# A change to a kernel

A Trainium2 kernel in raw Bass. Each change is traced through the code before it is run; then its result is given, and at the end why.

## The inputs

From the reference program:

~~~python
D_MODEL = 1024
BATCH = 1
SEQ = 512
DEPTH = 2
N_EVEN = (DEPTH + 1) // 2
N_ODD = DEPTH // 2
D_FF = 2816
MIX_WIDTH = D_MODEL
HALF = MIX_WIDTH // 2
CONV_WIDTH = 4
RG_WIDTH = HALF
RG_BLOCKS = 8
RG_BLK = RG_WIDTH // RG_BLOCKS
RG_C = 8.0
ML_HEADS = 4
ML_DH = HALF // ML_HEADS
ML_CHUNK = 64
ML_NORM_EPS = 1e-6
RK_WIDTH = HALF
RK_HEADS = 8
RK_DH = RK_WIDTH // RK_HEADS
RK_DECAY_LORA = 32
RK_A_LORA = 32
RK_G_LORA = 64
RK_NORM_EPS = 64e-5
GLA_HEADS = 4
GLA_DK = 64
GLA_DV = HALF // GLA_HEADS
GLA_GATE_LORA = 16
GLA_TAU = 16.0
GLA_CHUNK = 64
GLA_NORM_EPS = 1e-5
DEEPNORM_ALPHA = (2.0 * DEPTH) ** 0.25
DEEPNORM_BETA = (8.0 * DEPTH) ** -0.25
LN_EPS = 1e-5
EVEN_SIZES = (RG_WIDTH, RG_WIDTH, 2 * HALF, HALF, HALF, 2 * ML_HEADS)
EVEN_IN = sum(EVEN_SIZES)
RK_SIZES = (RK_WIDTH, RK_WIDTH, RK_WIDTH, RK_DECAY_LORA, RK_A_LORA, RK_G_LORA)
RK_IN = sum(RK_SIZES)
GLA_SIZES = (GLA_HEADS * GLA_DK, GLA_HEADS * GLA_DK, HALF, GLA_GATE_LORA, HALF)
GRID_W = 64
NA_KH = 8
def setup_inputs(seed=0):
    out = dict(first_inputs(seed))
    for name, value in second_inputs(seed + 1).items():
        if name != "x":
            out[name + "_2"] = value
    return out
def setup_inputs(seed=0):
    import zlib
    import numpy as np
    out = dict(_drawn_inputs(seed))
    spreads = {}
    factors = {'mem_norm_g_2': 2.716}
    for name, (base, spread) in spreads.items():
        noise = np.random.default_rng([zlib.crc32(name.encode()), seed]).standard_normal(out[name].shape)
        drawn = base * np.exp(spread * noise) if base else spread * noise
        out[name] = __import__('jax').numpy.asarray(drawn.astype(out[name].dtype))
    for name, factor in factors.items():
        out[name] = (out[name] * factor).astype(out[name].dtype)
    return out
~~~

## The kernel

This version passes the check below. Parts that the changes do not touch are left out, as marked.

~~~python
from contextlib import ExitStack, nullcontext
import numpy as np
import concourse.bass as bass
from concourse import mybir
from dataclasses import dataclass
F32 = mybir.dt.float32
F32R = mybir.dt.float32r
ALU = mybir.AluOpType
ACT = mybir.ActivationFunctionType
AX_X = mybir.AxisListType.X
P = 128
S = 512
D = 1024
KT = D // P
DEPTH = 2
# ... lines 16 to 19 left out
LOG_EXP = "natural_log_exp_and_others"
# ... lines 21 to 34 left out
class Signal:
    def __init__(self, sem, base=PRIME):
        self.sem, self.base = sem, base
    def at(self, n):
        return self.base + n
# ... lines 40 to 62 left out
    at = 0
# ... lines 64 to 102 left out
MEMORY_AHEAD = 2
# ... lines 104 to 120 left out
    at, out = 0, {}
# ... lines 122 to 130 left out
        at = start[name]
# ... lines 132 to 164 left out
class Chain:
    def __init__(self, eng, sig):
        self.eng, self.sig, self.n = eng, sig, 0
# ... lines 168 to 171 left out
    def wait(self, n=None):
        self.eng.wait_ge(self.sig.sem, self.sig.at(self.n if n is None else n))
def constants():
    eye = np.eye(P, dtype=np.float32)
    half = np.kron(np.eye(2, dtype=np.float32), np.ones((64, 64), np.float32))
# ... lines 177 to 193 left out
def program(nc, t):
# ... lines 195 to 198 left out
    with ctx:
        def sb(name, shape, dt=F32, scope=ctx):
            return scope.enter_context(nc.sbuf_tensor(name, shape, dt))
        signals = {}
        def signal(name):
            if name not in signals:
                signals[name] = Signal(ctx.enter_context(nc.semaphore(name)))
            return signals[name]
# ... lines 207 to 223 left out
        bank = [two_banks[:, 0:S], two_banks[:, S:]]
        bank += [ctx.enter_context(nc.psum_tensor(f"bank{b}", [P, S], F32)) for b in range(2, 8)]
        const = {name: consts[:, n, :] if n < 2 else mixer_consts[:, n - 2, :] for n, name in enumerate(const_names)}
# ... lines 227 to 241 left out
        zsum_ready, mean_ready, centred = signal("zsum_ready"), signal("mean_ready"), signal("centred")
        lead_scaled, lead_shifted, var_ready = signal("lead_scaled"), signal("lead_shifted"), signal("var_ready")
        square_ready, square_used, scale_ready = signal("square_ready"), signal("square_used"), signal("scale_ready")
        scaled, x_ready, split_ready = signal("scaled"), signal("x_ready"), signal("split_ready")
        act_ready, product_ready, rounded = signal("act_ready"), signal("product_ready"), signal("rounded")
        rest_ready, z_ready = signal("rest_ready"), signal("z_ready")
        bank_free = [signal("bank_free0"), signal("bank_free1")]
        dve_chain, act_chain = signal("dve_chain"), signal("act_chain")
        gates_ready, decay_ready, inflow_ready, state_ready = (
            signal(n) for n in ("gates_ready", "decay_ready", "inflow_ready", "state_ready"))
        qk_ready, vt_ready, vt_psum, rows_ready, frame_ready, u_ready = (
            signal(n) for n in ("qk_ready", "vt_ready", "vt_psum", "rows_ready", "frame_ready", "u_ready"))
        score_ready, weight_arg, weight_ready, floor_ready, masked = (
            signal(n) for n in ("score_ready", "weight_arg", "weight_ready", "floor_ready", "masked"))
        attended, h_ready, y_ready, pair_ready = (signal(n) for n in ("attended", "h_ready", "y_ready", "pair_ready"))
        corner_ready, corner_psum, corner_copied = (signal(n) for n in ("corner_ready", "corner_psum", "corner_copied"))
        beside_ready = signal("beside_ready")
        mem_squared, mem_scaled, kv_used = signal("mem_squared"), signal("mem_scaled"), signal("kv_used")
        kv_values, kv_keys = signal("kv_values"), signal("kv_keys")
# ... lines 261 to 263 left out
        kv_kept = nc.dram_tensor("kv_kept", (DEPTH, 2, P, 512), F32, kind="Internal").ap()
        inverse_ready, upper_ready = signal("inverse_ready"), signal("upper_ready")
# ... lines 266 to 271 stand in the diff
        x_back = Signal(ctx.enter_context(nc.semaphore("x_back")), 0)
        gate_psum, branch_ready, o_rounded, o_ready = (signal(n) for n in ("gate_psum", "branch_ready", "o_rounded", "o_ready"))
        top_ready = signal("top_ready")
        block_hi, block_lo, block_used, block_sums = (signal(n) for n in ("block_hi", "block_lo", "block_used", "block_sums"))
        combined, first_copied = signal("combined"), signal("first_copied")
        t_raw, t_rounded, t_low = (signal(n) for n in ("t_raw", "t_rounded", "t_low"))
# ... lines 278 to 280 left out
        def end_stage(**counts):
            for name, n in counts.items():
                signals[name].advance(n)
            stage_no[0] += 1
        def half(n0, i, u):
# ... lines 286 to 321 left out
        def linear(pe, out, s, at, kts, hi, lo, first=True, last=True, group=True):
# ... lines 323 to 339 left out
        def stage_block(joined=False):
            if not joined:
                blocks.close()
                open_block[0] = blocks.enter_context(nc.Block())
            return nullcontext(open_block[0])
# ... lines 345 to 402 left out
        def lead_vector(dve, n0, third=CHUNK):
            nb = norm[0]
            def centre(t, k):
                x = X[:, k, halves[t]]
                dve.tensor_tensor(x, x, bank[7 - t][:, 0:HS], ALU.subtract).then_inc(lead_shifted.sem, 1)
# ... lines 408 to 541 left out
        def centre_vector(dve, n, scale, b, before=BEFORE, shift=SHIFT):
# ... lines 543 to 1271 left out
                def at(kb, *shape, rows=P, of=arena):
                    n = int(np.prod(shape))
                    ap = of[0:rows, kb * 256:kb * 256 + n]
                    return ap.rearrange("p (a b) -> p a b", b=shape[-1])
# ... lines 1276 to 1537 left out
        def mlstm(at, U, QK, O, VT, stack, picks, ucol):
# ... lines 1539 to 1557 left out
                    def scores(h):
                        pe.wait_ge(inflow_ready.sem, inflow_ready.at(ST * h))
                        for st in range(ST):
                            pe.matmul(score_at(st), QK[:, 4 + h, st * P:(st + 1) * P], QK[:, h, span(st)],
                                      start=True, stop=True).then_inc(score_ready.sem, 1)
# ... lines 1563 to 1621 left out
                    def factor(h):
                        r = rs[:, h % 2, :]
                        act.wait_ge(square_used.sem, square_used.at(h + 1))
                        act.wait_ge(y_ready.sem, y_ready.at(h - 1))
                        act.activation(r, bank[3][:, :], ACT.Ln, bias=col("eps_ml")).then_inc(scale_ready.sem, 1)
                        act.wait_ge(scale_ready.sem, scale_ready.at(2 * h + 1))
                        act.activation(r, r, ACT.Exp, scale=-0.5).then_inc(scale_ready.sem, 1)
# ... lines 1629 to 1726 left out
            end_stage(psum_ready=H4, score_ready=ST * H4, weight_arg=ST * H4, weight_ready=ST * H4, inflow_ready=ST * H4, floor_ready=H4,
                      masked=ST * H4, attended=H4, gates_ready=H4, decay_ready=2 * H4, h_ready=H4, den_ready=H4,
                      square_ready=H4, square_used=H4, scale_ready=2 * H4, y_ready=H4, rounded=H4, x_ready=4, rest_ready=H4,
                      split_ready=4, dve_chain=2 * H4)
        def odd_mixer(l):
            n0 = c_next[0]
            c_next[0] = n0 + ODD_TILES // 2
            with ExitStack() as scope:
                arena = sb("odd_arena", [P, 99 * 256], F32, scope)
                def at(kb, *shape, rows=P):
                    n = int(np.prod(shape))
                    ap = arena[0:rows, int(kb * 256):int(kb * 256) + n]
                    return ap if len(shape) == 1 else ap.rearrange("p (a b) -> p a b", b=shape[1])
                RK = at(0, 13, S)
                one_less = sb("rk_one_less", [P, 17], F32, scope)
                OG = at(56, 4, S)
                GO = at(64, 4, S)
                lora, scan_reset = stats[:, 0, :], stats[:, 1, :]
# ... lines 1745 to 1747 left out
        def gla(n0, at, RK, one_less, OG, lora, scan_reset):
            n = ODD_TILES // 2 - 2
            C, NB, H4 = 64, S // P, 4
            NC = S // C
# ... lines 1752 to 1756 left out
            K2 = at(52, 2, S)
            VT = at(72, NB, S)
            K2T = at(80, 2, S)
            ST = at(84, NC + 1, 2 * P)
# ... lines 1761 to 1767 left out
            with stage_block(True) as block:
# ... lines 1769 to 1779 left out
                def _(pe):
# ... lines 1781 to 1813 left out
                    def scores(bb):
                        if bb:
                            pe.wait_ge(masked.sem, masked.at(1))
                        else:
                            pe.wait_ge(decay_ready.sem, decay_ready.at(3))
                        for b in (2 * bb, 2 * bb + 1):
                            for h in range(H4):
                                f, k, tok = slice(64 * (h % 2), 64 * (h % 2) + 64), h // 2, slice(b * P, (b + 1) * P)
                                to = 256 * (b % 2) + P * k
                                mm = pe.matmul(bank[6 + h % 2][:, to:to + P], GK[f, k, tok], GQ[f, k, tok],
                                               start=True, stop=True)
                        mm.then_inc(score_ready.sem, 1)
                    def key_values(bb):
# ... lines 1827 to 1829 left out
                        for b in (2 * bb, 2 * bb + 1):
                            for c in range(2):
                                tok = slice(C * c, C * c + C)
                                for h in range(H4):
                                    f, k = slice(64 * (h % 2), 64 * (h % 2) + 64), h // 2
                                    src = 256 * (b % 2) + P * k + 64 * (h % 2)
# ... lines 1836 to 1931 left out
                def _(dve):
# ... lines 1933 to 1940 left out
                    def shift(j):
                        dve.wait_ge(chunk_used.sem, PRIME + n0 + j + 1)
                        for v in range(2):
# ... lines 1944 to 1949 left out
                            last = dve.scalar_tensor_tensor(
# ... lines 1951 to 1953 left out
                    def mask_scores(bb):
                        m = mask[:, :].bitcast(mybir.dt.uint32).unsqueeze(1).broadcast_to([P, 2, P])
                        dve.wait_ge(score_ready.sem, score_ready.at(bb + 1))
                        for b in (2 * bb, 2 * bb + 1):
                            for r in range(2):
                                src = bank[6 + r][:, 256 * (b % 2):256 * (b % 2) + 256]
# ... lines 1960 to 1962 left out
                    def states(bb):
                        dve.wait_ge(qk_ready.sem, qk_ready.at(bb + 1))
                        for c in range(4 * bb, 4 * bb + 4):
                            if c:
                                dve.wait_ge(state_ready.sem, state_ready.at(2 * c))
                            for k in range(2):
                                src = 256 * (c // 2 % 2) + P * k
# ... lines 1970 to 2018 left out
            end_stage(bank_free0=6, bank_free1=5, product_ready=1, psum_ready=1, vt_psum=NB + 2, decay_ready=3,
                      vt_ready=NB + 2, score_ready=2, qk_ready=2, masked=2, state_ready=2 * NC, attended=H4, act_chain=2,
                      gates_ready=5, frame_ready=2, dve_chain=2 + 13 + 3, **lead_counts())
        def rwkv(n0, at, RK, one_less, OG, GO, lora, reset):
            C, NB = 64, S // P
            NC = S // C
            kappa = float(np.exp(-0.5))
            KD, BI = at(26, 4, S), at(34, 4, S)
            BV = at(42, 4, S)
            last = at(54, 4, NC)
            masks = at(54.25, 3 * P + 32)
            strict, incl, low = masks[:, 0:P], masks[:, P:2 * P], masks[:, 2 * P:2 * P + 32]
# ... lines 2031 to 2038 stand in the diff
            spare = [x_spare[:, k:k + 2, :].rearrange("p a b -> p (a b)") for k in (0, 2, KT, KT + 2)]
            return [at(72, KT * P), at(88, KT * P), at(50, KT * P)] + spare
# ... lines 2041 to 2044 left out
        def kv_product(pe, at, mem, n, ks=range(KT)):
# ... lines 2046 to 2049 left out
            if kind == "k":
                for k in ks:
                    if n == 0:
                        pe.wait_ge(mem_scaled.sem, mem_scaled.at(k + 1))
# ... lines 2054 to 2063 left out
        def rwkv_features(n0, at, RK, one_less, KD, BI, BV, GO, last, masks, kappa, lora, reset):
            C = 64
# ... lines 2066 to 2069 left out
            CI = CUM
            NORM_BANK = (2, 3, 6, 7)
# ... lines 2072 to 2074 left out
            with stage_block() as block:
# ... lines 2076 to 2183 left out
                def _(dve):
                    ch = Chain(dve, dve_chain)
                    def early(k):
                        r, key, sq = RK[:, k, :], RK[:, 4 + k, :], bonus_in[k]
                        dve.wait_ge(square_used.sem, square_used.at(k + 1))
                        dve.tensor_scalar(RN[:, k, :], bank[NORM_BANK[k]][:, :], 1e-24, None, ALU.max).then_inc(scaled.sem, 1)
# ... lines 2190 to 2193 left out
                        dve.tensor_tensor(CP[:, k, :], CUM[:, k, :], LW[:, k, :], ALU.subtract).then_inc(frame_ready.sem, 1)
                        dve.wait_ge(rows_ready.sem, rows_ready.at(k + 1))
                        ch.add(dve.tensor_tensor(key, key, sq, ALU.mult))
                        ch.wait()
                        dve.scalar_tensor_tensor(out=sq, in0=r, scalar=col("rk_r_k", k), in1=key,
                                                 op0=ALU.mult, op1=ALU.mult).then_inc(product_ready.sem, 1)
# ... lines 2200 to 2206 stand in the diff
                        ch.add(dve.tensor_tensor(KD[:, k, :], RN[:, k, :], BI[:, k, :], ALU.mult))
                        ch.wait()
                        dve.tensor_tensor(BI[:, k, :], KD[:, k, :], A[:, k, :], ALU.mult).then_inc(h_ready.sem, 1)
                    def factors(k):
                        r, key, ci = RK[:, k, :], RK[:, 4 + k, :], CI[:, k, :]
                        dve.wait_ge(decay_ready.sem, decay_ready.at(k + 1))
                        dve.tensor_tensor(r, r, CE[:, k % 2, :], ALU.mult).then_inc(r_scaled.sem, 1)
# ... lines 2214 to 2220 stand in the diff
                        if k == 3:
                            c = n0 + 1
                            split_lo(dve, c - c % 2, 0, c % 2, CHUNK)
# ... lines 2224 to 2227 left out
                            factors(k - 1)
                        if k >= 2:
                            bonus(k - 2)
# ... lines 2231 to 2238 stand in the diff
            T = two_banks[:, :].rearrange("p (s t) -> p s t", t=C)
            prod = at(84, C * C)
            sq, rs = at(88, 2, S), at(92, 2, S)
            H4 = 4
            TB, TA = at(56, 32, C), LS
# ... lines 2244 to 2248 left out
            keys, values = at(94, DEPTH, 512), at(50, DEPTH, 512)
            corner = [stats[:, 1, :].rearrange("p (h s) -> p h s", s=C), at(96, 16, C)]
            def rows(c):
# ... lines 2252 to 2260 stand in the diff
                        load_kv_tile(sp, at, n)
                    sp.wait_ge(dve_chain.sem, dve_chain.at(1))
# ... lines 2263 to 2265 left out
                    for l in range(DEPTH):
                        sp.wait_ge(kv_values.sem, kv_values.at(l + 1))
                        sp.dma_start(kv_kept[l, 1], values[:, l, :]).then_inc(kv_stored, 16)
                    sp.wait_ge(kv_used.sem, kv_used.at(KV - MEMORY_AHEAD))
                    c = c_next[0] + 1
                    fetch(sp, c - c % 2, 0, c % 2, CHUNK)
                    for l in range(DEPTH):
                        sp.wait_ge(kv_keys.sem, kv_keys.at(l + 1))
                        sp.dma_start(kv_kept[l, 0], keys[:, l, :]).then_inc(kv_stored, 16)
                @block.tensor
                def _(pe):
# ... lines 2277 to 2287 left out
                    def centre(h):
                        pe.wait_ge(centred.sem, centred.at(h))
                        pe.matmul(bank[5][:, :], const["centre_p"], OG[:, h, :], start=True, stop=True)\
                            .then_inc(mean_ready.sem, 1)
# ... lines 2292 to 2296 left out
                    def scores(out, r, n, c, left):
                        f = slice(64 * r, 64 * r + 64)
                        tok = [slice(n // 4 * P + C * q, n // 4 * P + C * q + C) for q in (c, c - left)]
                        return pe.matmul(out[rows(c), cells(n)], KD[f, n % 4, tok[0]], BI[f, n % 4, tok[1]],
                                         start=True, stop=True)
                    def diagonal(r, half):
                        for n in range(8 * half, 8 * half + 8):
                            for c in range(4):
                                mm = scores(bank[r], r, n, c, 0)
                        if half:
                            mm.then_inc(score_ready.sem, 1)
                    def beside(r):
                        for n in range(16):
                            for c in (1, 3):
                                mm = scores(bank[2 + r], r, n, c, 1)
                        mm.then_inc(beside_ready.sem, 1)
                    def corner_product(m):
                        for n in range(16 * m, 16 * m + 16):
                            for c in (0, 2):
                                mm = pe.matmul(bank[2 + m][rows(c), cells(n)], corner[n // 4 % 2][rows(c + 1), 4 * (n // 8) + n % 4, :],
                                               TB[rows(c + 1), n, :], start=True, stop=True)
                        mm.then_inc(corner_psum.sem, 1)
                    def corner_result(m):
                        pe.wait_ge(corner_copied.sem, corner_copied.at(m + 1))
                        for n in range(16 * m, 16 * m + 16):
                            for c in (0, 2):
# ... lines 2323 to 2341 stand in the diff
                    kv_product(pe, at, mem, 3)
                    pe.wait_ge(corner_ready.sem, corner_ready.at(2))
                    memory_mean()
                    pe.wait_ge(scale_ready.sem, scale_ready.at(2 * H4))
# ... lines 2346 to 2350 left out
                    pe.wait_ge(z_ready.sem, z_ready.at(1))
                    pe.wait_ge(inverse_ready.sem, inverse_ready.at(1))
# ... lines 2353 to 2361 stand in the diff
                    def centre(h):
                        act.wait_ge(mean_ready.sem, mean_ready.at(h + 1))
                        act.wait_ge(square_used.sem, square_used.at(h - 1))
                        act.activation(sq[:, h % 2, :], bank[5][:, :], ACT.Square).then_inc(square_ready.sem, 1)
                        act.activation(OG[:, h, :], bank[5][:, :], ACT.Copy).then_inc(centred.sem, 1)
                    def factor(h):
                        r = rs[:, h % 2, :]
                        act.wait_ge(square_used.sem, square_used.at(h + 1))
                        act.wait_ge(y_ready.sem, y_ready.at(h - 1))
                        act.activation(r, bank[6 + h % 2][:, :], ACT.Ln, bias=col("eps_gla")).then_inc(scale_ready.sem, 1)
                        act.wait_ge(scale_ready.sem, scale_ready.at(2 * h + 1))
                        act.activation(r, r, ACT.Exp, scale=-0.5).then_inc(scale_ready.sem, 1)
# ... lines 2374 to 2378 left out
                    def corners(r):
                        act.wait_ge(beside_ready.sem, beside_ready.at(r + 1))
                        for c in (1, 3):
                            ins = act.activation(corner[r][rows(c), :, :],
                                                 bank[2 + r][rows(c), :].rearrange("p (h s) -> p h s", s=C), ACT.Copy)
                        ins.then_inc(corner_ready.sem, 1)
                    def memory_squares():
                        act.wait_ge(mem_loaded, 64)
                        for ks, out in squares:
                            act.activation(out, out, ACT.Square).then_inc(mem_squared.sem, 1)
                    def memory_factor():
                        act.wait_ge(mean_ready.sem, mean_ready.at(H4 + 1))
                        act.wait_ge(y_ready.sem, y_ready.at(H4 - 1))
                        act.activation(mfac, bank[3][:, 0:M], ACT.Ln, bias=col("eps_rms")).then_inc(scale_ready.sem, 1)
                        act.wait_ge(scale_ready.sem, scale_ready.at(2 * H4 + 1))
                        act.activation(mfac, mfac, ACT.Exp, scale=-0.5).then_inc(scale_ready.sem, 1)
                    def memory_values(l):
                        for m in range(2):
                            ins = act.activation(values[:, l, m * M:(m + 1) * M], bank[5 + 2 * l][:, m * M:(m + 1) * M], ACT.Copy,
# ... lines 2398 to 2414 stand in the diff
                    factor(3)
                    gain(1)
# ... lines 2417 to 2421 left out
                    act.wait_ge(mean_ready.sem, mean_ready.at(H4 + 2))
                    act.activation(mcol, bank[3][:, M:M + 2], ACT.Copy).then_inc(z_ready.sem, 1)
                    act.wait_ge(z_ready.sem, z_ready.at(1))
                    act.wait_ge(kv_used.sem, kv_used.at(6 - MEMORY_AHEAD))
                    for l in range(DEPTH):
                        memory_values(l)
                    for m in range(2):
                        act.wait_ge(corner_psum.sem, corner_psum.at(m + 1))
                        for c in (0, 2):
# ... lines 2431 to 2441 stand in the diff
                        if h < H4:
                            pool.wait_ge(scale_ready.sem, scale_ready.at(2 * h + 2))
                            pool.tensor_tensor(OG[:, h, :], OG[:, h, :], rs[:, h % 2, :], ALU.mult).then_inc(rest_ready.sem, 1)
                            pool.wait_ge(rest_ready.sem, rest_ready.at(h + 1))
                            pool.tensor_tensor(OG[:, h, :], OG[:, h, :], GO[:, h, :], ALU.mult).then_inc(y_ready.sem, 1)
                        if h:
                            pool.wait_ge(rounded.sem, rounded.at(h))
# ... lines 2449 to 2454 stand in the diff
                    for r in range(2):
                        dve.wait_ge(score_ready.sem, score_ready.at(r + 1))
                        dve.tensor_tensor(LT.rearrange("p (b r k) s -> p b r k s", r=2, k=4)[:, :, r, :, :],
                                          bank[r][:, :].rearrange("p (b k s) -> p b k s", k=4, s=C),
                                          low.unsqueeze(1).unsqueeze(1).broadcast_to([P, NB, 4, C]), ALU.mult)                            .then_inc(masked.sem, 1)
                    dve.wait_ge(masked.sem, masked.at(2))
                    ch.add(dve.transpose(LS[:, :, :], LT[:, :, :].rearrange("p h s -> p s h")))
                    dve.wait_ge(columns_zero.sem, columns_zero.at(1))
# ... lines 2463 to 2472 left out
                    dve.wait_ge(pool_zero.sem, pool_zero.at(1))
                    dve.transpose(TB[:, :, :].rearrange("p h t -> p t h"), T[:, :, :].rearrange("p s t -> p t s"))\
                        .then_inc(inverse_ready.sem, 1)
                    dve.transpose(TA[:, :, :].rearrange("p h s -> p s h"), T[:, :, :]).then_inc(inverse_ready.sem, 1)
                    dve.wait_ge(inverse_ready.sem, inverse_ready.at(1))
                    for c in range(4):
                        dve.tensor_copy(BD[rows(c), :, rows(c % 2)], TB[rows(c), :, :])
                    dve.wait_ge(scale_ready.sem, scale_ready.at(2 * H4 + 2))
                    for l in range(DEPTH):
                        if l:
                            dve.wait_ge(corner_psum.sem, corner_psum.at(2))
                            dve.wait_ge(kv_used.sem, kv_used.at(KV - MEMORY_AHEAD))
# ... lines 2485 to 2498 stand in the diff
                return slice(64 * (h // 4), 64 * (h // 4) + 64), h % 4
            TURNS = (0, 4, 1, 5, 2, 6, 3, 7)
# ... lines 2501 to 2504 left out
            def rows(c):
                return slice(C * c, C * c + C)
            def wide_bank(b):
                return b[:, :].rearrange("p (k t) -> p k t", k=4)
            def cells(h):
                at = P * (h % 4) + 64 * (h // 4)
# ... lines 2511 to 2517 stand in the diff
                        tok = slice(b * P, (b + 1) * P)
                        lhs, lk, rhs, rk = ((RK, 4, KD, 0), (BI, 0, RK, 0), (RK, 4, RK, 0))[x]
                        for h in TURNS:
                            f, k = heads(h)
                            mm = pe.matmul(bank[2 * x + h // 4][:, (h % 4) * P:(h % 4) * P + P],
                                           lhs[f, lk + k, tok], rhs[f, rk + k, tok], start=True, stop=True)
                        mm.then_inc(score_ready.sem, 1)
# ... lines 2525 to 2531 left out
                    def gates(b, part):
                        for k in (2 * part, 2 * part + 1):
                            mm = pe.matmul(GATE[:, k * P:(k + 1) * P], lora[64:P, k * P:(k + 1) * P], RK[64:P, 12, tokens(b)],
# ... lines 2535 to 2537 left out
                    def turn(b, x):
                        if b > 1 and x == 0:
                            pe.wait_ge(scale_ready.sem, scale_ready.at(2 * b - 2))
                        elif b > 1 and x == 1:
                            pe.wait_ge(product_ready.sem, product_ready.at(b - 1))
                        tok = slice(b * P, (b + 1) * P)
                        if x == 2:
# ... lines 2545 to 2551 stand in the diff
                                mm = pe.matmul(out, RK[:, 8 + k, tok], half_centre, start=True, stop=True)
                            else:
                                mm = pe.transpose(out, (KD[:, k, tok], B2[:, k, :], K2[:, k, :])[x], ident)
                        mm.then_inc(vt_psum.sem, 1)
                    def before(b):
                        turn(b, 0)
                        scores(b, 0)
# ... lines 2559 to 2565 stand in the diff
                        scores(b, 2)
                        pe.wait_ge(masked.sem, masked.at(3 * b + 1))
                        pe.wait_ge(vt_ready.sem, vt_ready.at(4 * b + 4))
                        for h in TURNS:
                            mm = pe.matmul(bank[0][:, cells(h)], M[:, h, :], VT[:, cells(h)], start=True, stop=True)
                        mm.then_inc(attended.sem, 1)
                        pe.wait_ge(masked.sem, masked.at(3 * b + 2))
                        for h in TURNS:
                            f, k = heads(h)
                            for q in range(NC):
                                mm = pe.matmul(bank[1 + q][f, k * 64:k * 64 + 64], KDT[rows(q), cells(h)],
                                               BD[rows(q), H8 * b + h, :], start=True, stop=True)
                        mm.then_inc(attended.sem, 1)
# ... lines 2579 to 2614 left out
                    def output(b):
# ... lines 2616 to 2618 left out
                        for h in TURNS:
                            pe.matmul(o(h, slice(0, P)), VT[:, cells(h)], A2[:, h, :], start=h % 4 == 0, stop=False,
                                      skip_group_check=True)
                        for h in TURNS:
                            pe.matmul(o(h, slice(0, P)), SA[:, cells(h)], A1[:, h, :], start=False, stop=False,
                                      skip_group_check=True)
                        for c in range(NC):
                            at_ = b * P + C * c
                            for h in TURNS:
                                f, k = heads(h)
# ... lines 2629 to 2635 stand in the diff
                        if b + 1 < NB:
                            before(b + 1)
                        output(b)
                    pe.wait_ge(lo_ready.sem, PRIME + c_out + 1)
                    part_of_output(pe, c_out, 0, range(4, KT), True)
                    pe.wait_ge(scale_ready.sem, scale_ready.at(2 * NB - 2))
# ... lines 2642 to 2647 left out
                    pe.wait_ge(lo_ready.sem, PRIME + c_out + 2)
                    for i in (2, 3):
                        part_of_output(pe, c_out, i, range(4, KT), True)
# ... lines 2651 to 2657 stand in the diff
                        for r, bk in ((0, 5), (1, 2)):
                            f = slice(64 * r, 64 * r + 64)
                            ins = act.activation(KD[f, :, b * P:(b + 1) * P],
                                                 bank[bk][f, :].rearrange("p (k t) -> p k t", k=4), ACT.Copy)
                        ins.then_inc(y_ready.sem, 1)
                    def square(b):
                        act.wait_ge(y_ready.sem, y_ready.at(b + 1))
                        act.activation(RK[:, 0:4, tokens(b)], KD[:, :, tokens(b)], ACT.Square).then_inc(square_ready.sem, 1)
                    def factor(b):
                        rs = RK[:, 4:8, tokens(b)]
                        act.wait_ge(square_used.sem, square_used.at(b + 1))
                        act.activation(rs, wide_bank(NORM), ACT.Ln, bias=col("eps_rk")).then_inc(scale_ready.sem, 1)
                        act.wait_ge(scale_ready.sem, scale_ready.at(2 * b + 1))
                        act.activation(rs, rs, ACT.Exp, scale=-0.5).then_inc(scale_ready.sem, 1)
# ... lines 2672 to 2687 stand in the diff
                        act.wait_ge(attended.sem, attended.at(3 * b + 1))
                        act.activation(U[:, :], bank[0][:, :], ACT.Copy).then_inc(u_ready.sem, 1)
                        act.wait_ge(attended.sem, attended.at(3 * b + 2))
                        for q in range(NC):
                            ins = act.activation(W1[:, :, rows(q)], bank[1 + q][:, 0:256].rearrange("p (k t) -> p k t", k=4),
                                                 ACT.Copy)
                        ins.then_inc(u_ready.sem, 1)
                        for c in range(NC):
                            p = rows(c)
# ... lines 2697 to 2711 left out
                def _(pool):
# ... lines 2713 to 2723 left out
                    def low(b):
# ... lines 2725 to 2743 left out
                def _(dve):
# ... lines 2745 to 2752 left out
                    def gate(b):
# ... lines 2754 to 2760 left out
                        y = KD[:, :, tokens(b)]
                        dve.tensor_tensor(y, y, wide_bank(GATE), ALU.mult).then_inc(product_ready.sem, 1)
                    def mask_scores(b, x):
                        out, m = ((M, strict), (A1, incl), (A2, incl))[x]
                        dve.wait_ge(score_ready.sem, score_ready.at(3 * b + x + 1))
                        for v in range(2):
                            ins = dve.tensor_tensor(out[:, 4 * v:4 * v + 4, :],
                                                    bank[2 * x + v][:, :].rearrange("p (h t) -> p h t", h=4),
                                                    m.unsqueeze(1).broadcast_to([P, 4, P]), ALU.mult)
                        ins.then_inc(masked.sem, 1)
                    for b in range(NB):
                        mask_scores(b, 0)
                        if b:
                            dve.wait_ge(pair_ready.sem, pair_ready.at(b))
                        mask_scores(b, 1)
                        if b == 0:
                            dve.wait_ge(kv_stored, 32 * DEPTH)
# ... lines 2778 to 2797 left out
            end_stage(y_ready=NB, score_ready=3 * NB, vt_psum=4 * NB, decay_ready=2 * NB, vt_ready=4 * NB,
                      masked=3 * NB, attended=3 * NB, u_ready=2 * NB, state_ready=NC * NB + 1, qk_ready=NC * NB,
                      h_ready=NC * NB, upper_ready=NC * NB, psum_ready=NC * NB, pair_ready=NB, rest_ready=NC * NB,
# ... lines 2801 to 2812 left out
        def next_vector(dve, work, gain, l, acc, n0):
            ln, nb = post[0] is None, post[0] or norm[0]
            def centre(t, k):
                x = X[:, k, halves[t]]
                dve.tensor_tensor(x, x, bank[7 - t][:, 0:HS], ALU.subtract).then_inc(lead_shifted.sem, 1)
# ... lines 2818 to 2832 left out
            def low(t, k):
# ... lines 2834 to 3065 left out
        QA, KA, QB, KB, QM, VALUES_A, VALUES_B = 0, 3, 6, 9, 12, 14, 17
        M = 256
        SCALE = 64.0 ** -0.5
        def attention(l, work):
            n0 = c_next[0]
            NQ = 10
            with ExitStack() as scope:
                factor = sb(f"a{l}_factor", [P, S], F32, scope)
# ... lines 3074 to 3077 left out
                Q = sb(f"a{l}_qkv", [P, 20, S], F32, scope)
# ... lines 3079 to 3280 left out
                        def turn(p):
                            pe.wait_ge(scaled.sem, scaled.at(2 * p + 2))
                            if p:
                                pe.wait_ge(u_ready.sem, u_ready.at(p))
                            else:
                                pe.wait_ge(vt_ready.sem, vt_ready.at(NT))
                            for r in range(2):
                                for j in range(width(p) // P):
                                    out = bank[2 + r][:, j * P:(j + 1) * P] if j < 4 else \
                                        bank[5][:, 256 * r + (j - 4) * P:256 * r + (j - 3) * P]
                                    mm = pe.transpose(out, SC[:, 2 * (p % 2) + r, j * P:(j + 1) * P], ident)
                            mm.then_inc(masked.sem, 1)
# ... lines 3293 to 3849 left out
        at = 64 * (b % 2)
# ... lines 3851 to 3861 left out
        at = np.broadcast_to(kr - r + 7, seen.shape), np.where(seen, key - col + 15, 0)
# ... lines 3863 to 3901 left out
~~~

## The check

Each version is built for the chip and then run in the instruction-level simulator with its race detector on. The run must end, and the outputs must be finite and agree with the reference within bounds. A version can fail by a data race, a semaphore race, a deadlock, NaN or inf, wrong values, a read of memory that it has not written, or a refusal by the build. The simulator fills memory that was never written with NaN and refuses most reads of bytes that still belong to an earlier tile.

## Change 1, to the kernel above

~~~diff
--- before.py
+++ after.py
@@ -266,6 +266,7 @@
         den_ready = signal("den_ready")
         columns_zero = signal("columns_zero")
         pool_zero, r_scaled = signal("pool_zero"), signal("r_scaled")
+        rows_scaled, bonus_left, corner_left = signal("rows_scaled"), signal("bonus_left"), signal("corner_left")
         conv_a, conv_b = signal("conv_a"), signal("conv_b")
         x_kept = nc.dram_tensor("x_kept", (P, KT, S), F32, kind="Internal").ap()
         x_stored = Signal(ctx.enter_context(nc.semaphore("x_stored")), 0)
@@ -2031,8 +2032,28 @@
             half_centre = masks[:, 2 * P + 32:]
             BD = at(64, 8 * NB, C)
             rwkv_features(n0, at, RK, one_less, KD, BI, BV, GO, last, masks, kappa, lora, reset)
-            rwkv_solve(at, KD, BI, BD, low, OG, GO)
-            rwkv_chunks(at, RK, KD, BI, BV, BD, last, strict, incl, half_centre, lora)
+            lead = FirstTurns(at, KD)
+            rwkv_solve(at, KD, BI, BD, low, OG, GO, lead)
+            rwkv_chunks(at, RK, KD, BI, BV, BD, last, strict, incl, half_centre, lora, lead)
+        class FirstTurns:
+            BANKS = {0: 7, 2: 2, 1: 3}
+            def __init__(self, at, KD):
+                self.KDT, self.VT, self.BT, self.KT2 = (at(72 + 2 * n, S) for n in range(4))
+                self.B2, self.K2 = (at(84 + 2 * n, 4, P) for n in range(2))
+                self.KD = KD
+            def turn(self, pe, x):
+                if x == 0:
+                    pe.wait_ge(kv_values.sem, kv_values.at(DEPTH))
+                else:
+                    pe.wait_ge(decay_ready.sem, decay_ready.at({2: 1, 1: 2}[x]))
+                for k in range(4):
+                    src = self.KD[:, k, 0:P] if x == 0 else (self.K2 if x == 2 else self.B2)[:, k, :]
+                    mm = pe.transpose(bank[self.BANKS[x]][:, k * P:(k + 1) * P], src, const["identity"])
+                mm.then_inc(vt_psum.sem, 1)
+            def copy(self, act, x):
+                act.wait_ge(vt_psum.sem, vt_psum.at({0: 1, 2: 2, 1: 3}[x]))
+                out = {0: self.KDT, 2: self.KT2, 1: self.BT}[x]
+                act.activation(out[:, :], bank[self.BANKS[x]][:, :], ACT.Copy).then_inc(vt_ready.sem, 1)
         M = 256
         KV = 4 * DEPTH
         def kv_buffers(at):
@@ -2200,7 +2221,8 @@
                     def bonus(k):
                         dve.wait_ge(attended.sem, attended.at(k + 1))
                         dve.wait_ge(rest_ready.sem, rest_ready.at(k + 1))
-                        dve.tensor_tensor(BV[:, k, :], bank[NORM_BANK[k]][:, :], RK[:, 8 + k, :], ALU.mult)
+                        dve.tensor_tensor(BV[:, k, :], bank[NORM_BANK[k]][:, :], RK[:, 8 + k, :], ALU.mult)\
+                            .then_inc(bonus_left.sem, 1)
                     def keys(k):
                         dve.wait_ge(scale_ready.sem, scale_ready.at(4 + k + 1))
                         dve.wait_ge(product_ready.sem, product_ready.at(k + 1))
@@ -2214,7 +2236,7 @@
                         dve.tensor_tensor(key, key, ci, ALU.mult)
                         dve.wait_ge(h_ready.sem, h_ready.at(k + 1))
                         dve.tensor_tensor(KD[:, k, :], KD[:, k, :], CP[:, k, :], ALU.mult).then_inc(rest_ready.sem, 1)
-                        dve.tensor_tensor(BI[:, k, :], BI[:, k, :], ci, ALU.mult)
+                        dve.tensor_tensor(BI[:, k, :], BI[:, k, :], ci, ALU.mult).then_inc(rows_scaled.sem, 1)
                     dve.wait_ge(loads_done, loads.at(32))
                     for k in range(4):
                         early(k)
@@ -2231,8 +2253,8 @@
                     dve.wait_ge(loads_done, loads.at(48))
             loads.advance(48)
             end_stage(rows_ready=4, gates_ready=4, psum_ready=4, square_ready=4, square_used=4, product_ready=4,
-                      attended=4, h_ready=4, scale_ready=8, scaled=4, frame_ready=4, decay_ready=4, r_scaled=4, rest_ready=4, gate_psum=2, mem_scaled=KT, kv_used=MEMORY_AHEAD, dve_chain=4 * 3, act_chain=4 * 2)
-        def rwkv_solve(at, KD, BI, BD, low, OG, GO):
+                      attended=4, h_ready=4, scale_ready=8, scaled=4, frame_ready=4, decay_ready=4, r_scaled=4, rows_scaled=4, bonus_left=4, rest_ready=4, gate_psum=2, mem_scaled=KT, kv_used=MEMORY_AHEAD, dve_chain=4 * 3, act_chain=4 * 2)
+        def rwkv_solve(at, KD, BI, BD, low, OG, GO, lead):
             C, NB, H8 = 32, S // P, 8
             LT = at(72, 32, C)
             LS = at(76, C, C)
@@ -2252,9 +2274,12 @@
                 return slice(C * c, C * c + C)
             def cells(n):
                 return slice(C * (n % 16), C * (n % 16) + C)
-            with stage_block() as block:
+            with stage_block(True) as block:
                 @block.sync
                 def _(sp):
+                    sp.wait_ge(rows_scaled.sem, rows_scaled.at(0))
+                    sp.wait_ge(kv_used.sem, kv_used.at(0))
+                    sp.wait_ge(score_ready.sem, score_ready.at(2))
                     for ks, out in squares:
                         sp.dma_start(out, t["mem"][:, ks, :].rearrange("p k m -> p (k m)")).then_inc(mem_loaded, 16)
                     for n in range(2, 6):
@@ -2323,19 +2348,21 @@
                                 mm = pe.matmul(bank[m][rows(c), cells(n)], TA[rows(c), n, :], half_product[rows(c), n, :],
                                                start=True, stop=True)
                         mm.then_inc(corner_psum.sem, 1)
-                    diagonal(0, 0)
-                    diagonal(0, 1)
+                    pe.wait_ge(gate_psum.sem, gate_psum.at(0))
+                    pe.wait_ge(rows_scaled.sem, rows_scaled.at(0))
+                    for r in range(2):
+                        for half in range(2):
+                            diagonal(r, half)
                     centre(0)
-                    diagonal(1, 0)
+                    pe.wait_ge(bonus_left.sem, bonus_left.at(0))
+                    beside(0)
                     centre(1)
                     mean_square(0)
-                    diagonal(1, 1)
+                    beside(1)
                     centre(2)
                     mean_square(1)
-                    beside(0)
                     centre(3)
                     mean_square(2)
-                    beside(1)
                     pe.wait_ge(centred.sem, centred.at(H4))
                     kv_product(pe, at, mem, 2)
                     mean_square(3)
@@ -2353,9 +2380,12 @@
                     for m in range(2):
                         corner_product(m)
                     kv_product(pe, at, mem, 7, range(2, 6))
+                    lead.turn(pe, 0)
                     pe.wait_ge(inverse_ready.sem, inverse_ready.at(2))
                     for m in range(2):
                         corner_result(m)
+                    lead.turn(pe, 2)
+                    lead.turn(pe, 1)
                     kv_product(pe, at, mem, 7, range(6, KT))
                 @block.scalar
                 def _(act):
@@ -2398,17 +2428,17 @@
                                                  scale=mcol[:, m:m + 1])
                         ins.then_inc(kv_values.sem, 1)
                     act.preload_act_table_set(LOG_EXP)
-                    centre(0)
-                    centre(1)
-                    factor(0)
                     act.wait_ge(masked.sem, masked.at(2))
                     act.activation(T.rearrange("p (a s) t -> p a (s t)", a=8),
                                    const["identity"].unsqueeze(1).broadcast_to([P, 8, P]), ACT.Copy, scale=0.0)                        .then_inc(columns_zero.sem, 1)
+                    centre(0)
+                    centre(1)
+                    corners(0)
+                    factor(0)
                     centre(2)
-                    centre(3)
-                    corners(0)
                     corners(1)
                     factor(1)
+                    centre(3)
                     factor(2)
                     gain(0)
                     memory_squares()
@@ -2431,11 +2461,13 @@
                             ins = act.activation(half_product[rows(c), 16 * m:16 * m + 16, :],
                                                  bank[2 + m][rows(c), :].rearrange("p (h s) -> p h s", s=C), ACT.Copy)
                         ins.then_inc(corner_copied.sem, 1)
+                    lead.copy(act, 0)
                     for m in range(2):
                         act.wait_ge(corner_psum.sem, corner_psum.at(m + 3))
                         for c in (0, 2):
-                            act.activation(BD[rows(c), 16 * m:16 * m + 16, C:2 * C],
-                                           bank[m][rows(c), :].rearrange("p (h s) -> p h s", s=C), ACT.Copy, scale=-1.0)
+                            ins = act.activation(BD[rows(c), 16 * m:16 * m + 16, C:2 * C],
+                                                 bank[m][rows(c), :].rearrange("p (h s) -> p h s", s=C), ACT.Copy, scale=-1.0)
+                        ins.then_inc(corner_left.sem, 1)
                 @block.gpsimd
                 def _(pool):
                     for h in range(H4 + 1):
@@ -2449,6 +2481,8 @@
                             pool.tensor_tensor(x_lo[:, 3 + h, :], OG[:, h - 1, :], x_hi[:, 3 + h, :].bitcast(F32), ALU.subtract)
                     pool.wait_ge(y_ready.sem, y_ready.at(H4))
                     pool.memset(BD[:, :, 0:C], 0.0).then_inc(pool_zero.sem, 1)
+                    pool.wait_ge(inverse_ready.sem, inverse_ready.at(1))
+                    pool.wait_ge(mean_ready.sem, mean_ready.at(H4 + 1))
                 @block.vector
                 def _(dve):
                     ch = Chain(dve, dve_chain)
@@ -2485,14 +2519,15 @@
                         dve.tensor_tensor(keys[:, l, :].rearrange("p (v m) -> p v m", m=M),
                                           bank[4 + 2 * l][:, :].rearrange("p (v m) -> p v m", m=M),
                                           mfac[:, 0:M].unsqueeze(1).broadcast_to([P, 2, M]), ALU.mult).then_inc(kv_keys.sem, 1)
-            end_stage(mem_squared=3, z_ready=1, kv_used=KV - MEMORY_AHEAD, kv_values=DEPTH, kv_keys=DEPTH, pool_zero=1, inverse_ready=2, corner_ready=2, corner_psum=4, corner_copied=2, masked=2, score_ready=2, beside_ready=2, columns_zero=1, dve_chain=2 + 2 * (C - 1), mean_ready=H4 + 2, centred=H4,
+            end_stage(mem_squared=3, z_ready=1, kv_used=KV - MEMORY_AHEAD, kv_values=DEPTH, kv_keys=DEPTH, pool_zero=1, inverse_ready=2, corner_ready=2, corner_psum=4, corner_copied=2, corner_left=2, masked=2, score_ready=2, beside_ready=2, columns_zero=1, dve_chain=2 + 2 * (C - 1), mean_ready=H4 + 2, centred=H4,
                       square_ready=H4, square_used=H4, scale_ready=2 * H4 + 2, y_ready=H4, h_ready=H4, rounded=H4, rest_ready=H4)
-        def rwkv_chunks(at, RK, KD, BI, BV, BD, last, strict, incl, half_centre, lora):
+        def rwkv_chunks(at, RK, KD, BI, BV, BD, last, strict, incl, half_centre, lora, lead):
             C, NB, H8, NC = 64, S // P, 8, 2
             ident = const["identity"]
             M, A1, A2 = at(56, H8, P), at(60, H8, P), at(50, H8, P)
-            KDT, VT, BT, KT2, U, SA = (at(72 + 2 * n, S) for n in range(6))
-            B2, K2, W1 = (at(84 + 2 * n, 4, P) for n in range(3))
+            KDT, VT, BT, KT2 = lead.KDT, lead.VT, lead.BT, lead.KT2
+            U, SA = (at(80 + 2 * n, S) for n in range(2))
+            B2, K2, W1 = lead.B2, lead.K2, at(88, 4, P)
             ST = at(90, NC + 1, 4 * 64)
             DS = at(93, 4 * 64)
             def heads(h):
@@ -2511,7 +2546,7 @@
                 return slice(at, at + 64)
             def news(h):
                 return bank[3 - 3 * (h // 4)]
-            with stage_block() as block:
+            with stage_block(True) as block:
                 @block.tensor
                 def _(pe):
                     def scores(b, x):
@@ -2545,7 +2580,10 @@
                             pe.wait_ge(decay_ready.sem, decay_ready.at(2 * b + 1))
                         elif x == 1:
                             pe.wait_ge(decay_ready.sem, decay_ready.at(2 * b + 2))
-                        pe.wait_ge(vt_ready.sem, vt_ready.at(4 * b + (0, 0, 1, 2)[x]))
+                        if b:
+                            pe.wait_ge(vt_ready.sem, vt_ready.at(4 * b + (0, 0, 1, 2)[x]))
+                        else:
+                            pe.wait_ge(kv_keys.sem, kv_keys.at(0))
                         for k in range(4):
                             out = bank[7 if x == 1 else 6][:, k * P:(k + 1) * P]
                             if x == 3:
@@ -2559,7 +2597,10 @@
                         turn(b, 2)
                     def front(b):
                         turn(b, 3)
-                        turn(b, 1)
+                        if b:
+                            turn(b, 1)
+                        else:
+                            pe.wait_ge(vt_ready.sem, vt_ready.at(3))
                         pe.wait_ge(y_ready.sem, y_ready.at(b))
                         scores(b, 1)
                         pe.wait_ge(state_ready.sem, state_ready.at(NC * b + 1))
@@ -2629,7 +2670,8 @@
                                 mm = pe.matmul(o(h, rows(c)), ST[f, (NC * b + c) % (NC + 1), k * 64:k * 64 + 64],
                                                RK[f, k, at_:at_ + C], start=False, stop=c == NC - 1, skip_group_check=True)
                         mm.then_inc(pair_ready.sem, 1)
-                    before(0)
+                    pe.wait_ge(corner_left.sem, corner_left.at(0))
+                    scores(0, 0)
                     for b in range(NB):
                         front(b)
                         steps(b)
@@ -2651,7 +2693,7 @@
                 @block.scalar
                 def _(act):
                     def turned(b, x):
-                        out, bk, n = ((KDT, 6, 1), (BT, 7, 4), (KT2, 6, 2), (VT, 6, 3))[x]
+                        out, bk, n = ((KDT, 6, 1), (BT, 7, 4), (KT2, 6, 2), (VT, 6, 3) if b else (VT, 6, 4))[x]
                         act.wait_ge(vt_psum.sem, vt_psum.at(4 * b + n))
                         act.activation(out[:, :], bank[bk][:, :], ACT.Copy).then_inc(vt_ready.sem, 1)
                     def leave(b):
@@ -2672,16 +2714,17 @@
                     def round_(b):
                         act.wait_ge(product_ready.sem, product_ready.at(b + 1))
                         act.activation(x_hi[:, 0:4, tokens(b)], KD[:, :, tokens(b)], ACT.Copy).then_inc(rounded.sem, 1)
-                    act.preload_act_table_set(LOG_EXP)
+                    lead.copy(act, 2)
+                    lead.copy(act, 1)
                     for b in range(NB):
-                        turned(b, 0)
-                        turned(b, 2)
                         if b:
+                            turned(b, 0)
+                            turned(b, 2)
                             act.wait_ge(pair_ready.sem, pair_ready.at(b))
                             leave(b - 1)
                         turned(b, 3)
-                        turned(b, 1)
                         if b:
+                            turned(b, 1)
                             square(b - 1)
                         if b > 1:
                             round_(b - 2)
~~~

### Trace

1. Hunks in order.
 - Three signals: `rows_scaled`, `bonus_left`, `corner_left`.
 - `FirstTurns` holds KDT, VT, BT, KT2 (kb 72, 74, 76, 78), B2 and K2 (84, 86). `turn`/`copy` use banks 7, 2, 3 with `vt_psum` and `vt_ready`.
 - Features: increments on `bonus` and on the last BI product; both totals enter `end_stage`.
 - Solve: `stage_block(True)`, three sync waits, a new PE order, turns inserted, ACT reordered, `copy(act, 0)`, `corner_left`, two pool waits.
 - Chunks: `stage_block(True)`, tiles taken from `lead`, W1 at 88, PE waits on `kv_keys`, `vt_ready.at(3)` and `corner_left`, a new count for VT, and the table preload gone.

2. Names and counts. `rows_scaled` and `bonus_left` get one increment per k, 4 each, and `end_stage` advances by 4, so `at(0)` in solve means all four. `corner_left` gets one per m, 2, advanced by 2. `FirstTurns` is defined before `rwkv` is called and reaches `bank` and `const` by closure. `(VT, 6, 3) if b else (VT, 6, 4)` is one tuple element, so the indexing holds.

3. `vt_psum` and `vt_ready`, b = 0. Solve advances neither, so both stages share a base. PE gives 1 (KD), 2 (K2), 3 (B2), then `turn(0,3)` gives 4. ACT waits 1, 2, 3, 4 in that order and raises `vt_ready` to 1, 2, 3, 4. For b = 1 the old order resumes at 5. The printed consumer of VT waits `vt_ready.at(4 * b + 4)`, which covers VT and BT in either order. Waits in the omitted steps code cannot be read.

4. `decay_ready`. Solve does not advance it, so `at(1)` and `at(2)` there are the pool's chunk values for b = 0, K2 then B2, matching the old `turn`. Can PE in solve wait for pool code of the next stage without a cycle? Pool needs `inverse_ready.at(1)` and `mean_ready.at(H4 + 1)`; both come before `lead.turn(pe, 2)` in PE and DVE order. Pool's omitted `ends(0)` formerly ran before the K2 and B2 turns, so it has no dependence on them. DVE's second keys product waits for the last `kv_used`, which follows those turns; pool needs nothing printed from that DVE point. No cycle appears.

5. Arena overlaps, now without a barrier. KDT is 72..74. The weight buffers are 72, 88, 50 plus four spare, seven in all; tile 6 goes to 72..76 (its index is in omitted lines). KDT covers only k = 0..3, and those reads precede `lead.turn(pe, 0)`, whose `vt_psum` gates the copy. VT at 74..76 is written only after count 4, after the final kv product. KT2 and BT at 76..80 overlay TA, whose last reader is `corner_result`, before the PE turns that gate their copies.

6. B2 and K2 cover 84..88, which is `prod`. DVE finishes `prod` before the TB transpose raises `inverse_ready` to 1, and pool waits for it. ST at 90..93 and W1 at 88 overlay `sq`, `rs` and the weight buffer at 88: DVE writes ST after its waits for `pool_zero`, `scale_ready.at(2 * H4 + 2)` and `kv_used.at(KV - MEMORY_AHEAD)`, and ACT writes W1 after `attended.at(2)`, which PE raises behind `mean_square(3)` and its last kv product. M at 56..60 overlays TB; DVE writes it after PE's `scores(0,0)`, later in PE order than `corner_product`. A1 at 60..64 overlays OG; `scores(0,1)` needs `vt_ready.at(3)`, hence pool's `decay_ready`, hence pool past its OG reads. A2 at 50 waits `kv_stored, 32 * DEPTH`.

7. BD at 64..72. DVE's plain `tensor_copy` calls carry no increment. PE reads BD after `masked.at(3 * b + 2)`, a later DVE completion, and after `corner_left` for ACT's part. The DVE and ACT pieces take different rows or columns. Every write is ordered with its reader.

8. PSUM. Turn 0 in bank 7: `kv_values.at(DEPTH)` says ACT has read bank 7. Turns 2 and 1 in banks 2 and 3: `corner_result` already waited for both `corner_copied`. `scores(0,0)` in banks 0, 1 waits `corner_left`. `turn(0,3)` in bank 6 waits `kv_keys.at(0)`, after DVE read banks 4 and 6. `scores(0,1)` in banks 2, 3 waits `vt_ready.at(3)`. That list holds.

9. Head of solve. Does `diagonal` hit a bank still being read? It writes banks 0, 1 after `gate_psum.at(0)` and `rows_scaled.at(0)`. If PE itself raised `gate_psum`, the wait would protect no reader; the incrementer and the bank of that product are in omitted lines, so this stays open. `beside` writes 2, 3 after `bonus_left.at(0)`, which also frees 6, 7 before `mean_square`. `centre(0)` writes bank 5 sooner; its earlier user is omitted too.

10. ACT against PE at solve's head. ACT first waits `masked.at(2)`; DVE needs only the two diagonal scores, which PE issues first. ACT `centre(0)` then frees PE `centre(1)`; PE `mean_square(0)` frees `factor(0)`, whose `y_ready.at(-1)` is already met. `corners(0)` follows `beside(0)`; `corners(1)` follows `beside(1)`. PE `centre(3)` needs `centred` 3, from `centre(2)`, which needs `square_used` 1. ACT `centre(3)` comes after `factor(1)`, needing `square_used` 2, already raised. PE's wait for `centred.at(H4)` is met. No stall.

11. Corner 0 is `stats[:, 1, :]`, the scan reset. It is written after `beside_ready`, itself after `bonus_left.at(0)`, so DVE is finished with features. LT at 72 is written after PE's scores, hence after DVE's feature reads there.

12. Shared semaphores across stages. `rest_ready` is DVE's, then pool's; pool starts after `scale_ready`, which needs `masked.at(2)`, so DVE's feature waits are past. `decay_ready` passes to pool after `inverse_ready`. `y_ready` passes from pool to ACT at `leave(0)`, after `pair_ready`. No two writers overlap there.

13. Sync: the mem and tile loads wait `rows_scaled`, `kv_used` and `score_ready.at(2)`, so PE's feature reads are complete. `half_centre` is first read after `kv_keys`, and DVE had waited `loads.at(48)`. The removed preload named the LOG_EXP set that solve loads already.

14. Weighing. No printed line yields a fault. The riskiest new access is PE's early write of banks 0, 1 in `diagonal`, resting on `gate_psum.at(0)`, with bank 5 in `centre(0)` next; a failure would most likely be a race there. The next is KDT over the tile buffer at 72, closed by `kv_product(pe, at, mem, 6)` standing before `lead.turn(pe, 0)`. The forecast is a pass.

Verdict before the run: it passes the check (chance of passing: 73 in 100).

### Result

The version failed with a data race.

~~~text
RaceCondition: Single-core race (core 0)
WRITE(odd_arena) without proper synchronization with prior op READ(odd_arena) which is DVE instruction #1679, but this WRITE is only synchronized with DVE instructions through #1678.
Prior Instruction I-14064 : DVE TensorCopy wait:S[inverse_ready]>=5 out=[dt.float32@odd_arena_set+16384:[[25344, 32], [64, 32], [1, 32]]] in=[dt.float32@odd_arena_set+14336:[[25344, 32], [1, 1024]]] 
Current Instruction I-15051 : DVE TensorTensor wait:S[score_ready]>=25 out=[dt.float32@odd_arena_set+14336:[[25344, 128], [1, 512]]] in=[dt.float32@banks01_set:[[1024, 128], [1, 512]], dt.float32@odd_arena_set+13888:[[25344, 128], [0, 4], [1, 128]]] op=AluOpType.mult 
~~~

## Trying a fix

The current instruction writes `odd_arena` at 14336, which is 56 * 256: the first half of `M`, from bank 0 times `strict`, so `mask_scores(0, 0)`. The prior one, DVE #1679, reads 14336, which is `TB`, and writes 16384, which is `BD` at 64: the c = 0 turn of the solve's `tensor_copy` loop. Those four copies carry no increment. The `score_ready` that DVE awaits comes from PE, which last observed DVE at `inverse_ready.at(2)`, the `TA` transpose just before the copies, hence #1678. `stage_block(True)` in `rwkv_chunks` removed the boundary that had completed them. Trace step 6 checked only PE's readers of `TB`. A completion of a DVE instruction after the copies is needed. The `kv_keys` products are that; PE awaits them only after `scores(0, 0)`. Waiting in DVE leaves PE's early scores alone. `A1` is already behind that PE wait, and `A2` comes later in DVE order.

~~~diff
--- before.py
+++ after.py
@@ -2812,4 +2812,5 @@
                                                     m.unsqueeze(1).broadcast_to([P, 4, P]), ALU.mult)
                         ins.then_inc(masked.sem, 1)
+                    dve.wait_ge(kv_keys.sem, kv_keys.at(0))
                     for b in range(NB):
                         mask_scores(b, 0)
~~~

After `end_stage`, `kv_keys.at(0)` means both key products of the solve, which follow all four copies on DVE, so every read of `TB` is complete before `M` is written. No count changes. The second product needs only `kv_used` and `corner_psum`, both raised by PE before its chunk code, so no cycle arises. The remaining risk is another overlap, hidden so far, in left-out chunk code that lost the same boundary. A pass is likelier than not. Chance of passing: 77 in 100.

The patched version passed the check.

The run passes, so the simulator finds the order complete; the patched version was not run on a chip. The patch cures the fault: `M` now follows a DVE completion that lies behind every copy. It also waits for both `keys` products to complete, which the copies do not require. "A completion of a DVE instruction after the copies is needed" is too strict: an increment on the last `tensor_copy` would do, if DVE waited for it before writing `M`. "The second product needs only `kv_used` and `corner_psum`" leaves out the wait for `scale_ready` before the loop, which ACT raises. The lines that raise `kv_used` are left out, so the absence of a cycle rests on the run, which ended. The change is kept whole.

## Why change 1 failed

Off TensorE, an engine's program order alone does not order a write after an earlier read: the write's wait chain has to reach an increment at or after that read, or an explicit drain or a block boundary has to stand between. In the passing kernel, `stage_block()` closed the block between the stages.

A chip would likely not be harmed. By the Trainium skill's Vector engine page, an instruction whose start quadrant differs from the last one's is held until all earlier ones finish. The first `keys` product starts its output at partition 0, after a copy that wrote at `rows(3)`, so it is held, and `M` is written later.

The trace in hindsight. Step 6 counted PE as the only reader of `TB` and assumed nothing on DVE itself needed ordering. Step 7 had the other half in hand, "DVE's plain `tensor_copy` calls carry no increment", yet asked only who reads `BD`, never what the copies read. Their source `TB[rows(c), :, :]` and the address of `M` are both printed, as is the change to `stage_block(True)`.

Following `score_ready.at(1)` back through `corner_left`, `corner_psum` and `inverse_ready.at(2)` shows that the chain ends at the `TA` transpose, one instruction before the copies. So the sentence of step 14 "No printed line yields a fault" was false. That step placed the greatest risk in banks 0, 1 and 5. The patched version leaves those accesses unchanged and ran clean in the simulator.

To carry over. When a change joins two stages that a block boundary separated, list every earlier read and write of each reused range in SBUF or PSUM, those on the writing engine included. For each, unless both are TensorE's (row tiles apart), find an increment that the new write's wait chain reaches or, for compute instructions, an explicit drain of the one engine that both are on or a block boundary between them. The increment can sit on that access itself or, for a compute instruction, on it, a later one of the same engine or an explicit drain after it.
